# A change to a kernel

A Trainium2 kernel in Tile. Each change is traced through the code before it is run; then its result is given, and at the end why.

## The inputs

From the reference program:

~~~python
D_MODEL = 2048
BATCH = 1
SEQ = 512
DEPTH = 1
CHUNK = 64
N_META = 16
QB = 128
N_BUCKETS = 32
MAX_DISTANCE = 128
A_HEADS = 8
A_HEAD_DIM = 128
KV_RANK = 256
IDX_HEADS = 16
IDX_DIM = 64
TOPK_MAX = 256
B_HEADS = 8
B_QK_DIM = 64
B_V_DIM = 128
A_WIDTH = A_HEADS * A_HEAD_DIM
B_WIDTH = B_HEADS * B_V_DIM
IN_SIZES = (A_WIDTH, KV_RANK, A_WIDTH, IDX_HEADS * IDX_DIM, IDX_DIM, IDX_HEADS,
            2 * B_HEADS * B_QK_DIM, 2 * B_HEADS * B_QK_DIM, B_WIDTH, B_WIDTH,
            D_MODEL, D_MODEL)
IN_WIDTH = (3 * A_WIDTH + KV_RANK + IDX_HEADS * IDX_DIM + IDX_DIM + IDX_HEADS
            - A_WIDTH + 4 * B_HEADS * B_QK_DIM + 2 * B_WIDTH + 2 * D_MODEL)
EPS = 1e-6
kernel_name = "chunk_causal_dsa_diffattn_gated_hybrid"
_drawn_inputs = setup_inputs
def setup_inputs(seed: int = 0) -> dict:
    key = jax.random.key(seed)
    ks = jax.random.split(key, 18)
    f32 = jnp.float32
    nrm = lambda k, shape, s: jax.random.normal(k, shape, f32) * s
    L = DEPTH
    return {
        "x": nrm(ks[0], (BATCH, SEQ, D_MODEL), 1.0),
        "meta_tokens": nrm(ks[1], (N_META, D_MODEL), 1.0),
        "rel_bias": nrm(ks[2], (N_BUCKETS, A_HEADS + B_HEADS), 0.5),
        "pre_norm_w": 1.0 + nrm(ks[3], (L, D_MODEL), 0.02),
        "w_in": nrm(ks[4], (L, D_MODEL, IN_WIDTH), D_MODEL ** -0.5),
        "kv_norm_w": 1.0 + nrm(ks[5], (L, KV_RANK), 0.02),
        "w_uk": nrm(ks[6], (L, KV_RANK, A_HEADS, A_HEAD_DIM), KV_RANK ** -0.5),
        "w_uv": nrm(ks[7], (L, KV_RANK, A_HEADS, A_HEAD_DIM), KV_RANK ** -0.5),
        "idx_k_norm_w": 1.0 + nrm(ks[8], (L, IDX_DIM), 0.02),
        "idx_k_norm_b": nrm(ks[9], (L, IDX_DIM), 0.02),
        "diff_lambda": nrm(ks[10], (L, 4, B_QK_DIM), 0.1),
        "diff_subln_w": 1.0 + nrm(ks[11], (L, B_V_DIM), 0.02),
        "w_o_a": nrm(ks[12], (L, A_WIDTH, D_MODEL), A_WIDTH ** -0.5),
        "w_o_b": nrm(ks[13], (L, B_WIDTH, D_MODEL), B_WIDTH ** -0.5),
        "w_out": nrm(ks[14], (L, D_MODEL, D_MODEL), D_MODEL ** -0.5),
        "post_norm_w": 1.0 + nrm(ks[15], (L, D_MODEL), 0.02),
    }
def setup_inputs(seed=0):
    import zlib
    import numpy as np
    out = dict(_drawn_inputs(seed))
    spreads = {}
    factors = {'kv_norm_w': 8.0,
     'idx_k_norm_w': 4.185,
     'idx_k_norm_b': 4.735,
     'diff_subln_w': 3.893,
     'post_norm_w': 3.881}
    for name, (base, spread) in spreads.items():
        noise = np.random.default_rng([zlib.crc32(name.encode()), seed]).standard_normal(out[name].shape)
        drawn = base * np.exp(spread * noise) if base else spread * noise
        out[name] = __import__('jax').numpy.asarray(drawn.astype(out[name].dtype))
    for name, factor in factors.items():
        out[name] = (out[name] * factor).astype(out[name].dtype)
    return out
~~~

## The kernel

This version passes the check below. Parts that the changes do not touch are left out, as marked.

~~~python
from contextlib import ExitStack
import numpy as np
import concourse.bass as bass
# ... lines 4 to 9 stand in the diff
F16 = mybir.dt.float16
BF16 = mybir.dt.bfloat16
I32 = mybir.dt.int32
AF = mybir.ActivationFunctionType
ALU = mybir.AluOpType
AX = mybir.AxisListType
PSUM = bass.MemoryType.PSUM
P = 128
D = 2048
KT = D // P
NM = 16
SEQ = 512
T = NM + SEQ
TH = T // 2
NH = 8
NIH = 16
NB = SEQ // P
NKB = [NM + P * (b + 1) for b in range(NB)]
# ... lines 28 to 34 left out
NF = 656
# ... lines 36 to 41 left out
TILES = ([("ckv", j, OFF_CKV + P * j) for j in range(2)] + [("ik", 0, OFF_IK)]
         + [("iq", j, OFF_IQ + P * j) for j in range(8)]
         + [(n, h, o + P * h) for h in range(NH)
            for n, o in (("qb", OFF_QB), ("kb", OFF_KB), ("vb", OFF_VB))]
         + [("qa", h, OFF_QA + P * h) for h in range(NH)]
         + [("za", h, OFF_ZA + P * h) for h in range(NH)]
# ... lines 48 to 55 stand in the diff
TIDX = {(n, j): i - NFIRST for i, (n, j, _) in enumerate(TILES)}
def f32(ap):
    return ap.bitcast(F32)
@with_exitstack
def layer_kernel(ctx, tc, xt_d, xn_d, cols_d, w0_d, wi_d, wkv_d, wo_d, wout_d, lam_d, post_d,
                 oh_d, rb_d, out_d):
    nc = tc.nc
    fscr = nc.dram_tensor("bias_by_distance", [NIH, NF], F32, kind="Internal")
    frep = nc.dram_tensor("bias_rows", [NIH, P, NF], F32, kind="Internal")
    HB = [P, 512]
    uscr = [nc.dram_tensor(f"u{k}_f32", HB, F32, kind="Internal").ap() for k in range(KT)]
    oscr = [nc.dram_tensor(f"o{i}_f32", HB, F32, kind="Internal").ap() for i in range(2 * NH)]
    gscr = [nc.dram_tensor(f"og{i}_f32", HB, F32, kind="Internal").ap() for i in range(2 * NH)]
    sscr = [[nc.dram_tensor(f"sg{a}_{c}", HB, F32, kind="Internal").ap() for c in range(KT)] for a in range(2)]
    tscr = [nc.dram_tensor(f"wout_t{i + 1}", [8, P, 1024], F32, kind="Internal").ap() for i in range(4)]
    msq = nc.dram_tensor("o_sumsq", [NH, 512], F32, kind="Internal").ap()
    rsq = nc.dram_tensor("o_rstd", [NH, 512], F32, kind="Internal").ap()
    const = ctx.enter_context(tc.tile_pool(name="const", bufs=1))
    wpool = ctx.enter_context(tc.tile_pool(name="wpool", bufs=2))
    opool = ctx.enter_context(tc.tile_pool(name="opool", bufs=1))
    upool = ctx.enter_context(tc.tile_pool(name="upool", bufs=1))
    ps = ctx.enter_context(tc.tile_pool(name="ps", bufs=4, space=PSUM))
    ident = const.tile([P, P], F32, name="ident")
    make_identity(nc, ident)
    ones = const.tile([P, P], F32, name="ones")
    nc.vector.memset(ones, 1.0)
    eps = const.tile([P, 1], F32, name="eps")
    nc.vector.memset(eps, EPS)
    cols = const.tile([P, 21], F32, name="cols")
# ... lines 85 to 94 stand in the diff
    uH, uL = [None] * KT, [None] * KT
    def psum():
        return ps.tile([P, 512], F32, tag="a", name="acc")
    def squares(src, dst):
        junk = wpool.tile([P, 1024], BF16, tag="junk", name="junk", bufs=1)
        n = 1
        for x in src.shape[1:]:
            n *= x
# ... lines 103 to 122 stand in the diff
        if slots is not None:
            return split_parts(raw, slots)
        hi = wpool.tile(shape, F32R, tag="hi", name="hi", bufs=2)
        nc.scalar.copy(hi, raw)
        lo = wpool.tile(shape, F32R, tag="lo", name="lo", bufs=2)
        nc.vector.tensor_sub(lo, raw, f32(hi))
        return hi, lo
    def split_parts(raw, slots):
        parts = [pool.tile([P, 512], F32R, tag=tag, name="wt") for pool, tag in slots]
        for i in range(2):
            nc.scalar.copy(parts[i], raw[:, i, :])
            nc.vector.tensor_sub(parts[2 + i], raw[:, i, :], f32(parts[i]))
        return parts[:2], parts[2:]
# ... lines 136 to 154 stand in the diff
            k = slice(8 * hf, 8 * hf + 8)
            split16(self.hi[:, k], self.lo[:, k], self.raw[hf], self.s)
    units = {"todo": [], "now": [], "use": None}
    def advance(hf):
        q = units["now"]
        if hf == 0:
# ... lines 161 to 190 stand in the diff
            e = q[state["pos"]]
            spare = state["spare"][e[2] % 2] if e[0] == "out" and e[2] % 4 >= 2 else None
            state["ready"].append((e[:3],) + convert(e[3], e[4], spare))
            state["pos"] += 1
    def weights(n, j, hf):
        prefetch(4 if n == "out" else 2)
        key, hi, lo = state["ready"].pop(0)
        assert key == (n, j, hf), (key, (n, j, hf))
        return hi, lo
    wt = {"next": 0, "loaded": []}
    def wt_load(pool, tags):
        k, n = divmod(wt["next"], 2)
        wt["next"] += 1
        t = []
        for tag, (ci, di) in zip(tags, ((0, 0), (0, 1), (1, 0), (1, 1))):
            t.append(pool.tile(HB, F32, tag=tag, name="wt"))
            d = nc.sync.dma_start(t[-1], wout_d[ci, di, k, :, 512 * n:512 * n + 512])
            tc.keep_in_program_order(d)
        wt["loaded"].append((k, n, t))
# ... lines 210 to 218 left out
    def proj_iq(j):
        acc = psum()
        for hf in range(2):
            hi, lo = weights("iq", j, hf)
            for k in range(8):
                kk = 8 * hf + k
# ... lines 225 to 227 left out
    def proj_q(n, j):
        acc = psum()
        for hf in range(2):
            w = advance(hf)
            assert w.key == (n, j)
            for kk in range(8 * hf, 8 * hf + 8):
                mm3(acc, w.hi[:, kk], w.lo[:, kk], uH[kk][:, NM:T], uL[kk][:, NM:T],
                    kk == 0, kk == KT - 1)
            yield acc, w.un
    def proj_kv(n, j):
        acc = [psum(), psum()]
        for hf in range(2):
# ... lines 240 to 248 left out
        nc.scalar.activation(dst, ssq, AF.Sqrt, bias=eps, scale=1.0 / n)
# ... lines 250 to 253 left out
    keep = attn.enter_context(tc.tile_pool(name="keep", bufs=1))
    SC = [keep.tile([P, NKB[b]], F32, name=f"sc{b}") for b in range(NB)]
# ... lines 256 to 270 left out
    prep = ExitStack()
    pp = prep.enter_context(tc.tile_pool(name="prep", bufs=1))
    xT = [opool.tile([P, T], F32, tag=f"o{k}", name=f"x{k}") for k in range(KT)]
    def first_weights(kp, c0, c1):
        raw = wpool.tile([P, 2, 3 * P], F32, tag="raw", name="raw3", bufs=4)[:, :, :c1 - c0]
# ... lines 276 to 333 left out
    for r in range(2):
        c = wide_f32(12 + r, "ckv")
        nc.vector.tensor_mul(split2(c), halves(pc[r]), split2(rstd))
        ckv.append(c)
    nat = pp.tile([P, NB + 1, P], F32, name="nat")
    ikn = nat[:, :, :64]
    st = pp.tile([P, NB + 1], F32, name="st")
    stb = st.unsqueeze(2).to_broadcast([P, NB + 1, 64])
    sqc = pp.tile([P, T], F32, tag="sq", name="sqc", bufs=3)
    sqd = pp.tile([P, T], F32, tag="sq", name="sqd", bufs=3)
    rkv = wide_f32(10, "rkv")
    def side0():
        pa, pb = psum(), psum()
        for b in range(NB):
            nc.tensor.transpose(pa[:, b * P:(b + 1) * P], ikT[:, NM + b * P:NM + (b + 1) * P], ident)
        nc.tensor.transpose(pb[:NM, :P], ikT[:, :NM], ident)
        nc.gpsimd.memset(nat[:, NB, :], 0.0)
        nc.vector.tensor_copy(nat[:, :NB, :].rearrange("p a b -> p (a b)"), pa)
        nc.scalar.copy(nat[:NM, NB, :], pb[:NM, :P])
        nc.vector.tensor_scalar(iwn, nat[:, :NB, 64:80], IW_SCALE, None, op0=ALU.mult)
# ... lines 354 to 360 stand in the diff
        for d in (64, 0):
            nc.vector.tensor_tensor(nat[:, :, d:d + 64], ikn, stb, ALU.mult)
    def side1():
        lg = lgt()
        for b in range(NB):
            nc.tensor.transpose(lg[:, 0, b * P:(b + 1) * P], nat[:, b, :], ident)
        nc.tensor.transpose(lg[:, 1, :P], nat[:, NB, :], ident)
        nc.scalar.activation(ikT[:, NM:T], lg[:, 0, :], AF.Identity, scale=cols[:, 18:19], bias=cols[:, 19:20])
        nc.scalar.activation(ikT[:, :NM], lg[:, 1, :NM], AF.Identity, scale=cols[:, 18:19], bias=cols[:, 19:20])
        nc.scalar.copy(IKH, ikT)
        nc.vector.tensor_sub(IKL, ikT, f32(IKH))
        nc.scalar.activation(sqc, ckv[0], AF.Square)
        nc.scalar.activation(sqd, ckv[1], AF.Square)
        nc.gpsimd.tensor_add(sqc, sqc, sqd)
    def side2():
        pk = lgt()
        for t in range(2):
            nc.tensor.matmul(pk[:, t, :TH], ones, sqc[:, t * TH:(t + 1) * TH], start=True, stop=True)
        nc.scalar.activation(split2(rkv), halves(pk), AF.Sqrt, bias=eps, scale=1.0 / 256)
        nc.vector.reciprocal(rkv, rkv)
        for r in range(2):
            nc.vector.scalar_tensor_tensor(ckv[r], ckv[r], cols[:, 16 + r:17 + r], rkv,
                                           op0=ALU.mult, op1=ALU.mult)
# ... lines 384 to 413 stand in the diff
        u = upool.tile([P, 2, T], F16, tag=f"u{k}", name=f"u{k}")
        uH[k], uL[k] = u[:, 0], u[:, 1]
        split16(uH[k], uL[k], xT[k], gs[:, k:k + 1])
    piq = [psum(), psum()]
    nxt = [first_weights(kp, 3 * P, 5 * P) for kp in range(2)]
    for kp in range(KT // 2):
        hi, lo = nxt.pop(0)
        if kp + 2 < KT // 2:
            nxt.append(first_weights(kp + 2, 3 * P, 5 * P))
# ... lines 423 to 426 left out
        if kp == 1:
            u_scale()
        if kp == 2:
            side0()
        if kp == 5:
# ... lines 432 to 442 stand in the diff
    nc.scalar.activation(ldot, ldot, AF.Exp)
    nlam = pp.tile([P, 1], F32, name="nlam")
    nc.vector.tensor_sub(nlam, ldot[:, 1:2], ldot[:, 0:1])
    nc.vector.tensor_scalar(nlam, nlam, -LAM_INIT, None, op0=ALU.add)
    nc.vector.memset(pscale[:, 0:1], 1.0)
    nc.vector.tensor_copy(pscale[:, 1:2], nlam)
    prep.close()
    def stack64(psrc, scale, qpool, tag, bufs):
        q1 = qpool.tile([P, 512], F32R, tag=tag, name="q1", bufs=bufs)
        q2 = qpool.tile([P, 512], F32R, tag=tag, name="q2", bufs=bufs)
        a, b = (scale, scale) if isinstance(scale, float) else (scale[:64], scale[64:])
        nc.scalar.activation(q1[:64], psrc[:64], AF.Copy, scale=a)
        nc.scalar.activation(q2[64:], psrc[64:], AF.Copy, scale=b)
        nc.vector.scalar_tensor_tensor(q1[64:], psrc[:64], a, f32(q1[:64]),
                                       op0=ALU.mult, op1=ALU.subtract)
        nc.vector.scalar_tensor_tensor(q2[:64], psrc[64:], b, f32(q2[64:]),
                                       op0=ALU.mult, op1=ALU.subtract)
# ... lines 460 to 489 left out
    for j in range(8):
        if j < 2:
            acc = piq[j]
        else:
            for acc in proj_iq(j):
                for _ in range(NORMAL.pop(0)):
                    normalise(KN.pop(0))
                scores(*pend.pop(0))
            if j == 6:
                first_units([(n, h) for h in range(NH) for n in ("qb", "kb", "vb")]
                            + [("qa", h) for h in range(NH)] + [("za", h) for h in range(NDIRECT)])
            for h in BIAS_ORDER[:3] if j < 7 else BIAS_ORDER:
                nc.sync.dma_start(frep.ap()[h], bass.AP(tensor=fscr, offset=h * NF, ap=[[0, P], [1, NF]]))
            del BIAS_ORDER[:3]
        q1, q2 = stack64(acc, 1.0, ip, "qs", 6)
        pend += [(q1, 2 * j), (q2, 2 * j + 1)]
    for p_ in pend:
        scores(*p_)
# ... lines 508 to 513 stand in the diff
    ap_ = attn.enter_context(tc.tile_pool(name="attn", bufs=1))
    def topk_ops():
        for b in range(NB):
            n = NKB[b]
            yield lambda b=b, n=n: nc.vector.memset(SC[b][:64, n - 64:n], DENIED)
            full, rest = divmod(TOPK, 8)
            for r in range(full + (rest > 0)):
                def rnd(b=b, r=r):
                    m8 = ap_.tile([P, 8], F32, tag="mx", name="m8", bufs=MXB)
                    nc.vector.max(m8, SC[b])
# ... lines 524 to 526 left out
                    nc.vector.match_replace(SC[b], m8, SC[b], TAKEN)
                yield rnd
            yield lambda b=b: nc.vector.tensor_scalar(SC[b], SC[b], -3.0e38, NEG, op0=ALU.is_gt, op1=ALU.mult)
# ... lines 530 to 534 left out
        for _ in range(n):
# ... lines 536 to 555 left out
    def softmax(srcs, bias, dst, mx, z):
        at = 0
# ... lines 558 to 567 left out
        nc.scalar.activation(dst, dst, AF.Exp, bias=mx, accum_out=z)
    def p_tiles():
        return [ap_.tile([P, NKB[b]], F32, tag=f"pr{b}", name=f"pr{b}") for b in range(NB)]
    def pv_steps(pr, VH, VL, VM, done):
        def tpose(out, b, s):
            nc.tensor.transpose(out, pr[b][:, s], ident)
        def tr():
            groups = [[(3, 3), (0, 0), (0, 1), (0, 2)], [(0, 3), (1, 1), (1, 2), (1, 3)],
                      [(2, 2), (2, 3)]]
            at = 1
            for g in groups:
# ... lines 579 to 581 left out
                src = pt[:, :len(g) * P]
# ... lines 583 to 602 left out
    def b_attend(h, q, kk, vt):
        q1, q2 = q
        Vn = {}
        pr = p_tiles()
# ... lines 607 to 619 left out
        def blk(b):
# ... lines 621 to 624 left out
            dst = [pr[b], ap_.tile([P, T], F32, tag="p2", name="p2", bufs=4)[:, :n]]
            for m, qm in ((0, q1), (1, q2)):
                qs = qm[:, b * P:(b + 1) * P]
                src = []
                for s in [slice(0, NLB[b])] if b < 3 else [slice(0, TH), slice(TH, T)]:
                    lg = bank1()
                    mm2(lg[:, :s.stop - s.start], qs, kk[m][0][:, s], kk[m][1][:, s])
                    src.append(lg[:, :n if b < 3 else TH])
                softmax(src, gb, dst[m], mx[:, 2 * m:2 * m + 2], z[:, m:m + 1])
            nc.vector.reciprocal(z, z)
            nc.vector.tensor_mul(z, z, pscale)
            nc.vector.tensor_scalar(dst[0], dst[0], z[:, 0:1], None, op0=ALU.mult)
            nc.vector.scalar_tensor_tensor(dst[0], dst[1], z[:, 1:2], dst[0], op0=ALU.mult, op1=ALU.add)
        def done(o):
            ob = opool.tile(HB, F32, tag=f"o{h % 2}", name="ob")
            nc.scalar.copy(ob, o)
            nc.sync.dma_start(oscr[NH + h], ob)
            sq = opool.tile(HB, F32, tag=f"o{2 + h % 2}", name="sqo")
            nc.scalar.activation(sq, ob, AF.Square)
            pm = psum()
            nc.tensor.matmul(pm[:1], ones[:, :1], sq, start=True, stop=True)
            row = opool.tile(HB, F32, tag=f"o{4 + h % 2}", name="row")
            nc.scalar.copy(row[:1], pm[:1])
            nc.sync.dma_start(msq[h:h + 1], row[:1])
        def vsel(key):
            return lambda kt: Vn[key][:, kt, :]
# ... lines 651 to 669 stand in the diff
        for i, n in enumerate(("wuk", "wuv")):
            raw = ap_.tile([P, 2, 256], F32, tag="raw2", name="raw2", bufs=2)
            nc.sync.dma_start(raw, wkv_d[j, :, i])
            hi, lo = [ap_.tile([P, 2, 256], F32R, tag=n + x, name=n + x) for x in "hl"]
            nc.scalar.copy(hi, raw)
            nc.vector.tensor_sub(lo, raw, f32(hi))
            small[n, j] = hi, lo
    def a_keys(j):
        hi, lo = small.pop(("wuk", j))
        ks = []
        for i in range(2):
            kh = ap_.tile([P, T], F32R, tag="kk", name="kah", bufs=6)
            kl = ap_.tile([P, T], F32R, tag="kk", name="kal", bufs=6)
            for t in range(2):
                s = slice(TH * t, TH * t + TH)
                acc = psum()
                for r in range(2):
                    mm3(acc[:, :TH], hi[:, r, i * P:(i + 1) * P], lo[:, r, i * P:(i + 1) * P],
# ... lines 688 to 710 left out
    def a_attend(h, q, kk, v):
        qh, ql = q
        kh, kl = kk
        pr = p_tiles()
        g = bias_tile(h)
        def blk(b):
            mx = ap_.tile([P, 8], F32, tag="mx", name="mx", bufs=MXB)
            n = NKB[b]
            gm = ap_.tile([P, T], F32, tag="p2", name="gm", bufs=4)
# ... lines 720 to 722 left out
            src = []
# ... lines 724 to 740 left out
        for _ in range(n):
            if pending:
                pending.pop(0)()
    for h in range(NH):
        for acc, un in proj_q("qb", h):
            step(2 if len(pending) == 7 else 1)
            run_topk(TK.pop(0))
        q = stack64(acc, un, ap_, "q", 4)
        for i in range(2 if h else 0):
            wt_load(opool, [f"o{6 + 4 * ((h + i) % 2) + x}" for x in range(4)])
        for acc, un in proj_kv("kb", h):
            step()
            run_topk(TK.pop(0))
        kk = kstack(acc, un)
        if h == NH - 1:
# ... lines 756 to 758 left out
        for acc, un in proj_kv("vb", h):
            step()
            run_topk(TK.pop(0))
        vt = ap_.tile([P, T], F32, tag="vt", name="vt", bufs=1)
        for t in range(2):
            nc.scalar.activation(vt[:, t * TH:(t + 1) * TH], acc[t][:, :TH], AF.Copy, scale=un)
# ... lines 765 to 776 stand in the diff
        nc.vector.tensor_sub(tt[1], ub[:, 256:], tt[0])
        nc.gpsimd.tensor_sub(tt[3], ub[:, :256], tt[1])
        for i, t in ((0, t0), (2, t1)):
            hl = opool.tile([P, 2, 512], F16, tag=f"o{2 * k + i // 2}", name="tu")
            nc.scalar.copy(hl[:, 0], t)
# ... lines 782 to 789 stand in the diff
        step(len(pending) - 2)
        for acc, un in proj_q("qa", h):
            step()
        una = wpool.tile([P, 1], F32, tag="una", name="una", bufs=2)
        nc.vector.tensor_scalar(una, un, A_SCALE, None, op0=ALU.mult)
        qh = ap_.tile([P, 512], F32R, tag="q", name="qh", bufs=4)
        ql = ap_.tile([P, 512], F32R, tag="q", name="ql", bufs=4)
        nc.scalar.activation(qh, acc, AF.Copy, scale=una)
        nc.vector.scalar_tensor_tensor(ql, acc, una, f32(qh), op0=ALU.mult, op1=ALU.subtract)
        if h % 2 == 0:
            vs = a_values(h // 2)
# ... lines 801 to 808 stand in the diff
        for acc, un in proj_q("za", h):
            step()
        early.append((acc, un))
    attn.close()
    ps2 = ctx.enter_context(tc.tile_pool(name="ps2", bufs=4, space=PSUM))
    FACT = {1: ("A11", "B11"), 2: ("A12", "B21"), 3: ("S4", "B22"), 4: ("A22", "T4"),
            5: ("S1", "T1"), 6: ("S2", "T2"), 7: ("S3", "T3")}
    cnt = {"bank": 0, "conv": 0}
    def bank():
        pp_, tag = ((ps2, "b"), (ps, "a"))[cnt["bank"] % 2]
        cnt["bank"] += 1
        return pp_.tile([P, 512], F32, tag=tag, name="acc")
    class Pair:
        CHAIN = {1: "x", 6: "x", 7: "x", 4: "x", 5: "z", 3: "z", 2: "y"}
        def __init__(self, pool, load, con):
            self.pool, self.load, self.con = pool, load, con
# ... lines 825 to 835 stand in the diff
        def mm(self, i):
            c = self.CHAIN[i]
            if c not in self.bank:
                self.bank[c] = bank()[:, :256]
                first = True
            else:
                first = False
            acc = self.bank[c]
            hi, lo = self.w[FACT[i][0]]
            for k in range(8):
                bH, bL = u_opnd(FACT[i][1], k)
                last = k == 7 and i in (4, 3, 2)
                for x, (a, b) in enumerate(((hi, bH), (hi, bL), (lo, bH))):
                    nc.tensor.matmul(acc, a[:, k, :], b, start=first and k == 0 and x == 0,
                                     stop=last and x == 2, skip_group_check=True)
            v = self.v
            if i in (1, 5, 6):
                nc.scalar.copy(self.q(i), acc)
            elif i == 2:
                self.con.tiles()
                nc.vector.tensor_add(self.con.r[0][:, :256], acc, v[1])
            elif i == 7:
                nc.vector.tensor_add(self.con.r[1][:, 256:], acc, v[5])
            elif i == 3:
                nc.vector.tensor_add(self.con.r[0][:, 256:], acc, v[6])
                r = self.con.r[0]
                nc.scalar.activation(r, r, self.con.func, scale=self.un)
                self.con.end(0)
            elif i == 4:
                r = self.con.r[1]
# ... lines 866 to 898 stand in the diff
    def wide(nm, bufs=5):
        return zp.tile(HB, F32, tag="r", name=nm, bufs=bufs)
    rv = zp.tile([P, 32], F32, name="rv")
    nc.sync.dma_start(rv, msq.rearrange("h (a b) -> (h a) b", b=32))
    rstd_cols(rv, rv, P)
    nc.sync.dma_start(rsq.rearrange("h (a b) -> (h a) b", b=32), rv)
    def load_o(i):
        o = wide("o")
        nc.sync.dma_start(o, oscr[i])
        if i >= NH:
            r = wide("rb")
            nc.sync.dma_start(r, bass.AP(tensor=rsq.tensor, offset=rsq.offset + (i - NH) * 512,
# ... lines 911 to 917 stand in the diff
        else:
            nc.vector.scalar_tensor_tensor(sz, o, gsub, sz, op0=ALU.mult, op1=ALU.mult)
        squares(sz, ogq[:, i:i + 1])
        nc.sync.dma_start(gscr[i], sz)
    def u_opnd(bn, k):
        if bn[0] == "T":
# ... lines 924 to 934 stand in the diff
            split16(*pr.w[nm], pr.r[nm], pr.s)
        return prep
    def summed(nm, eng, x, op, y, tag):
        def prep(pr):
            t = zp.tile([P, 8, P], F32, tag=tag, name=nm)
            eng.tensor_tensor(t, pr.r[x], pr.r[y], op)
            pr.r[nm] = t
        return prep
    def chain(*fs):
        def prep(pr):
            for f in fs:
                f(pr)
        return prep
    PREP = {1: direct("A11"), 2: direct("A12"), 4: direct("A22"),
            5: chain(summed("S1", nc.vector, "A21", ALU.add, "A22", "s1"), direct("S1")),
            6: chain(summed("S2", nc.vector, "S1", ALU.subtract, "A11", "s2"), direct("S2")),
            7: chain(summed("S3", nc.vector, "A11", ALU.subtract, "A21", "s34"), direct("S3")),
            3: chain(summed("S4", nc.vector, "A12", ALU.subtract, "S2", "s34"), direct("S4"))}
# ... lines 953 to 960 stand in the diff
    class Gate:
        def __init__(self, func, end, begin=None):
            self.func, self.begin, self.end = func, begin, lambda x: end(x, self)
        def tiles(self):
            self.r = wide("r0"), wide("r1")
            if self.begin is not None:
                self.o = self.begin()
    pairs = []
    for i in list(range(NDIRECT, NH, 2)) + list(range(NH, 2 * NH, 2)):
        def end(x, d, i=i):
            gate_o(i + x, d.o[x], d.r[x])
        n, c0 = ("za", i) if i < NH else ("zb", i - NH)
        pairs.append(Pair(lambda: zp, u_loader(n, c0), Gate(AF.Silu, end, lambda i=i: [load_o(i), load_o(i + 1)])))
    for c in range(0, KT, 2):
        for ab, n in enumerate(("ga", "gb")):
# ... lines 976 to 1006 stand in the diff
                hl = ogs[i][0].tile([P, 2, 512], F16, tag=ogs[i][1], name="og")
                split16(hl[:, 0], hl[:, 1], g[:, y], OGS[i // NH][:, 0:1])
                OG[i] = (hl[:, 0], hl[:, 1])
    wo_todo = [(c, ab) for c in range(KT) for ab in range(2)]
    wo_now = []
    def wo_load():
        if wo_todo:
# ... lines 1014 to 1028 stand in the diff
    def wo_start():
        for _ in range(3):
            wo_load()
# ... lines 1032 to 1039 stand in the diff
    yg = ExitStack()
    yp = yg.enter_context(tc.tile_pool(name="yp", bufs=1))
    def load_sg(c):
        t = []
        for ab in range(2):
            t.append(yp.tile(HB, F32, tag="sg", name="sg", bufs=6))
            nc.sync.dma_start(t[ab], sscr[ab][c])
# ... lines 1047 to 1051 left out
    def mix_sums(k):
        lo, hi = mixf[k], mixf[k + 8]
        a11, a21, a12, a22 = lo[:, :256], lo[:, 256:], hi[:, :256], hi[:, 256:]
        sa, sb = [e[0].tile([P, 512], F32, tag=e[1], name="sm") for e in (xp[k], xp[8 + k])]
        s1, s2, s3, s4 = sa[:, :256], sa[:, 256:], sb[:, :256], sb[:, 256:]
        nc.vector.tensor_add(s1, a21, a22)
# ... lines 1058 to 1063 left out
        for _ in range(min(n, len(mtodo))):
# ... lines 1065 to 1077 left out
        for ab in range(2):
# ... lines 1079 to 1115 left out
        nc.scalar.activation(junk, c, AF.Square, accum_out=ss[:, b, n:n + 1])
# ... lines 1117 to 1182 left out
        accs = [[pool.tile([P, 512], F32, tag=tag, name="acc") for _ in range(2)] for _ in range(2)]
# ... lines 1184 to 1210 left out
def _layout(inp):
    a = {k: np.asarray(v) for k, v in inp.items()}
    f = np.float32
    stream = np.concatenate([a["meta_tokens"], a["x"][0]], axis=0)
# ... lines 1215 to 1225 left out
    for i, (n, _, c0) in enumerate(TILES[NFIRST:]):
# ... lines 1227 to 1241 left out
def kernel(**inputs):
# ... lines 1243 to 1249 left out
    for name in _INS:
        arr = np.ascontiguousarray(laid[name])
        arrays[f"in_{name}_dram"] = arr
        args.append(nc.dram_tensor(f"in_{name}_dram", arr.shape, _mybir.dt.from_np(arr.dtype),
                                   kind="ExternalInput").ap())
    for i, (shape, dtype) in enumerate(_OUTS):
        dt = _mybir.dt.from_np(np.dtype(dtype))
        args.append(nc.dram_tensor(f"out_{i}_dram", shape, dt, kind="ExternalOutput").ap())
# ... lines 1258 to 1261 left out
~~~

## The check

Each version is built for the chip and then run in the instruction-level simulator with its race detector on. The run must end, and the outputs must be finite and agree with the reference within bounds. A version can fail by a data race, a semaphore race, a deadlock, NaN or inf, wrong values, a read of memory that it has not written, or a refusal by the build. The simulator fills memory that was never written with NaN and refuses most reads of bytes that still belong to an earlier tile. Tile gives a tile its slot at its first write; tiles of one tag take their slots in the order in which the code first writes them, while other ready work may be reordered; a deadlock over slots is found when the kernel is built.

## Change 1, to the kernel above

~~~diff
--- before.py
+++ after.py
@@ -4,6 +4,7 @@
 import concourse.tile as tile
 from concourse import mybir
 from concourse.masks import make_identity
+from concourse import bass_isa
 from concourse._compat import with_exitstack
 F32 = mybir.dt.float32
 F32R = mybir.dt.float32r
@@ -48,8 +49,8 @@
          + [("zb", h, OFF_ZB + P * h) for h in range(NH)]
          + [(n, c, o + P * c) for c in range(KT) for n, o in (("ga", OFF_GA), ("gb", OFF_GB))])
 NFIRST = 5
-BOUND = 2.0 ** -28
-UBOUND = 2.0 ** -15
+EXP1 = 2.0 ** 23
+SFIELD, UFIELD = 203.0, 51.0
 MBUF = 10
 NDIRECT = 4
 OUT_ORDER = (1, 2, 6, 7, 5, 3, 4)
@@ -85,10 +86,6 @@
     nc.scalar.dma_start(cols, cols_d)
     gsub = const.tile([P, 1], F32, name="gsub")
     nc.vector.tensor_scalar(gsub, cols[:, 20:21], 1.0 - LAM_INIT, None, op0=ALU.mult)
-    bsum = const.tile([P, P], BF16, name="bsum")
-    nc.vector.memset(bsum, BOUND)
-    usum = const.tile([P, P], BF16, name="usum")
-    nc.vector.memset(usum, UBOUND)
     pscale = const.tile([P, 2], F32, name="pscale")
     gs = const.tile([P, KT], F32, name="gs")
     uexp = const.tile([P, 2], F32, name="uexp")
@@ -103,20 +100,25 @@
         j = junk[:, :n]
         if len(src.shape) == 3:
             j = j.rearrange("p (a b) -> p a b", a=src.shape[1])
-        with nc.allow_low_precision("a bound on the largest element"):
-            nc.scalar.activation(j, src, AF.Square, accum_out=dst)
-    def power_of_two(ssq, n, exps, mat, bank_):
-        r = bank_()
-        for i in range(n):
-            nc.tensor.matmul(r[:, :1], mat, ssq[:, i:i + 1], start=i == 0, stop=i == n - 1)
-        e = wpool.tile([P, 4], I32, tag="exp", name="exp", bufs=3)
-        nc.vector.tensor_scalar(e[:, 0:1], r[:, :1].bitcast(I32), 24, None, op0=ALU.logical_shift_right)
-        nc.vector.tensor_scalar(e[:, 1:2], e[:, 0:1], -1.0, 189.0, op0=ALU.mult, op1=ALU.add)
-        nc.vector.tensor_scalar(e[:, 2:3], e[:, 0:1], exps, None, op0=ALU.add)
+        nc.scalar.activation(j, src, AF.Square, accum_out=dst)
+    def over_rows(ssq):
+        r = wpool.tile([P, 16], F32, tag="rows", name="rows", bufs=4)[:, :ssq.shape[1]]
+        nc.gpsimd.partition_all_reduce(r, ssq, P, bass_isa.ReduceOp.max)
+        return r
+    def power_of_two(r, exps):
+        e = wpool.tile([P, 2], F32, tag="exp", name="exp", bufs=3)
+        if r.shape[1] > 1:
+            nc.vector.tensor_reduce(e[:, 0:1], r, AX.X, ALU.max)
+            r = e[:, 0:1]
+        t = e[:, 1:2].bitcast(I32)
+        nc.vector.tensor_scalar(t, r.bitcast(I32), 24, 23, op0=ALU.logical_shift_right, op1=ALU.logical_shift_left)
         sc = wpool.tile([P, 2], I32, tag="scale", name="scale", bufs=6)
-        nc.vector.tensor_scalar(sc, e[:, 1:3], 23, None, op0=ALU.logical_shift_left)
+        nc.vector.tensor_scalar(sc[:, 0:1], t, -1.0, SFIELD * EXP1, op0=ALU.mult, op1=ALU.add)
+        nc.vector.tensor_scalar(sc[:, 1:2], t, exps, None, op0=ALU.add)
         f = sc.bitcast(F32)
         return f[:, 0:1], f[:, 1:2]
+    def exps_with(dst, un, less=0.0):
+        nc.vector.tensor_scalar(dst, un.bitcast(I32), (UFIELD - 127.0 - less) * EXP1, None, op0=ALU.add)
     def convert(src, shape, slots=None):
         raw = (wpool if slots is None else state["rawpool"]).tile(shape, F32, tag="raw", name="raw", bufs=4 if slots is None else 2)
         nc.sync.dma_start(raw, src)
@@ -136,19 +138,24 @@
     def split16(hi, lo, src, s):
         nc.scalar.activation(hi, src, AF.Copy, scale=s)
         nc.vector.scalar_tensor_tensor(lo, src, s, hi, op0=ALU.mult, op1=ALU.subtract)
+    def raw_tile():
+        state["raws"] += 1
+        if state["raws"] % 3 == 0 and "rawx" in state:
+            return state["rawx"].tile([P, 8, P], F32, tag="rawx", name="raw", bufs=2)
+        return wpool.tile([P, 8, P], F32, tag="raw", name="raw", bufs=4)
     class Unit:
         def __init__(self, n, j):
-            self.key, self.raw, self.s = (n, j), [], None
+            self.key, self.raw = (n, j), []
+            self.ssq = wpool.tile([P, 2], F32, tag="ssq", name="ssq", bufs=4)
             for hf in range(2):
-                self.raw.append(wpool.tile([P, 8, P], F32, tag="raw", name="raw", bufs=4))
+                self.raw.append(raw_tile())
                 nc.sync.dma_start(self.raw[-1], wi_d[TIDX[n, j], :, 8 * hf:8 * hf + 8, :])
-        def bound(self):
-            self.ssq = wpool.tile([P, 4], BF16, tag="ssq", name="ssq", bufs=4)
-            for hf in range(2):
-                squares(self.raw[hf], self.ssq[:, hf:hf + 1])
+        def bound(self, hf):
+            squares(self.raw[hf], self.ssq[:, hf:hf + 1])
+            if hf == 1:
+                self.rows = over_rows(self.ssq)
         def scale(self):
-            self.s, self.un = power_of_two(self.ssq, 2, uexp[:, 1:2] if self.key[0] == "qb" else uexp[:, 0:1],
-                                           bsum, psum)
+            self.s, self.un = power_of_two(self.rows, uexp[:, 1:2] if self.key[0] == "qb" else uexp[:, 0:1])
             self.hi = wpool.tile([P, KT, P], F16, tag="hi", name="hi", bufs=2)
             self.lo = wpool.tile([P, KT, P], F16, tag="lo", name="lo", bufs=2)
         def split(self, hf):
@@ -161,30 +168,31 @@
             units["use"] = q.pop(0)
             if q:
                 q[0].scale()
-                q[0].split(0)
-            if units["todo"]:
-                q.append(Unit(*units["todo"].pop(0)))
-        else:
-            if q:
-                q[0].split(1)
-            if len(q) > 1:
-                q[1].bound()
+        if q:
+            q[0].split(hf)
+        if len(q) > 1:
+            q[1].bound(hf)
+        if hf == 0 and units["todo"]:
+            q.append(Unit(*units["todo"].pop(0)))
         return units["use"]
     def first_units(todo):
         units["todo"] = list(todo)
         a = Unit(*units["todo"].pop(0))
-        a.bound()
-        units["now"] = [a, Unit(*units["todo"].pop(0))]
+        a.bound(0)
+        a.bound(1)
+        b = Unit(*units["todo"].pop(0))
+        units["now"] = [a, b]
         a.scale()
         a.split(0)
         a.split(1)
-        units["now"][1].bound()
+        b.bound(0)
+        b.bound(1)
     stream = [("iq", j, hf, wi_d[TIDX["iq", j], :, 8 * hf:8 * hf + 8, :], [P, 8, P])
               for j in range(2, 8) for hf in range(2)]
     wsrc = {1: wout_d[0, 0], 2: wout_d[1, 0], 3: wout_d[1, 1], 4: tscr[3], 5: tscr[0], 6: tscr[1], 7: tscr[2]}
     ystream = [("out", i, k, wsrc[i][k].rearrange("p (a b) -> p a b", a=2), [P, 2, 512])
                 for i in OUT_ORDER for k in range(8)]
-    state = {"pos": 0, "ready": [], "stream": stream}
+    state = {"raws": 0, "pos": 0, "ready": [], "stream": stream}
     def prefetch(n):
         q = state["stream"]
         while len(state["ready"]) < n and state["pos"] < len(q):
@@ -354,7 +362,7 @@
         nc.vector.tensor_reduce(st, ikn, AX.X, ALU.add)
         nc.vector.tensor_scalar(st, st, 1.0 / 64, None, op0=ALU.mult)
         nc.vector.tensor_tensor(ikn, ikn, stb, ALU.subtract)
-        sqi = pp.tile([P, NB + 1, 64], F32, name="sqi")
+        sqi = SC[3][:, :(NB + 1) * 64].rearrange("p (a b) -> p a b", b=64)
         nc.vector.tensor_mul(sqi, ikn, ikn)
         nc.vector.tensor_reduce(st, sqi, AX.X, ALU.add)
         rstd_cols(st, st, 64)
@@ -384,30 +392,25 @@
             nc.scalar.copy(ckH[r], ckv[r])
             nc.vector.tensor_sub(ckL[r], ckv[r], f32(ckH[r]))
     def bias_rows():
-        oh = pp.tile([32, NF], F32, name="oh")
-        nc.scalar.dma_start(oh, oh_d)
-        rb = pp.tile([32, NIH], F32, name="rb")
+        oh = [SC[2 + t][:32, :NF // 2] for t in range(2)]
+        rb = SC[1][:32, :NIH]
         nc.scalar.dma_start(rb, rb_d)
         pf = lgt()
         for t in range(2):
-            nc.tensor.matmul(pf[:NIH, t, :NF // 2], rb, oh[:, t * NF // 2:(t + 1) * NF // 2],
-                             start=True, stop=True)
+            nc.scalar.dma_start(oh[t], oh_d[:, t * NF // 2:(t + 1) * NF // 2])
+            nc.tensor.matmul(pf[:NIH, t, :NF // 2], rb, oh[t], start=True, stop=True)
         fsb = pp.tile([NIH, NF], F32, name="fsb")
         nc.vector.tensor_copy(split2(fsb), pf[:NIH, :, :NF // 2])
         nc.scalar.dma_start(fscr.ap(), fsb)
     def u_scale():
-        g2 = pp.tile([P, KT], BF16, name="g2")
-        gsum = pp.tile([P, 1], BF16, name="gsum")
-        with nc.allow_low_precision("a bound on the largest element"):
-            nc.scalar.activation(g2, cols[:, :KT], AF.Square, accum_out=gsum)
-        zero = pp.tile([P, 1], F32, name="zero")
-        nc.vector.memset(zero, 65.0)
-        s, un = power_of_two(gsum, 1, zero, usum, psum)
+        g2 = pp.tile([P, KT], F32, name="g2")
+        gsum = pp.tile([P, 1], F32, name="gsum")
+        nc.scalar.activation(g2, cols[:, :KT], AF.Square, accum_out=gsum)
+        nc.vector.tensor_scalar(gsum, gsum, 4.0 * D, None, op0=ALU.mult)
+        s, un = power_of_two(over_rows(gsum), UFIELD * EXP1)
         nc.vector.tensor_scalar(gs, cols[:, :KT], s, None, op0=ALU.mult)
-        ue = pp.tile([P, 1], I32, name="ue")
-        nc.vector.tensor_scalar(ue, un.bitcast(I32), 23, None, op0=ALU.logical_shift_right)
-        nc.vector.tensor_scalar(uexp[:, 0:1], ue, 65.0 - 127.0, None, op0=ALU.add)
-        nc.vector.tensor_scalar(uexp[:, 1:2], ue, 65.0 - 127.0 - 3.0, None, op0=ALU.add)
+        exps_with(uexp[:, 0:1], un)
+        exps_with(uexp[:, 1:2], un, 3.0)
     def normalise(k):
         (nc.vector if k % 5 == 0 else nc.gpsimd).tensor_mul(xT[k], xT[k], rstd)
         nc.scalar.dma_start(uscr[k], xT[k][:, NM:T])
@@ -432,11 +435,11 @@
             bias_rows()
     side1()
     side2()
-    lamb = pp.tile([P, 4, 64], F32, name="lamb")
-    nc.scalar.dma_start(lamb.rearrange("p a b -> p (a b)"),
+    lamb = SC[1][:, :256].rearrange("p (a b) -> p a b", b=64)
+    nc.scalar.dma_start(SC[1][:, :256],
                         bass.AP(tensor=lam_d.tensor, offset=lam_d.offset, ap=[[0, P], [1, 256]]))
     ldot = pp.tile([P, 2], F32, name="ldot")
-    lj = pp.tile([P, 64], F32, name="lj")
+    lj = SC[0][:, :64]
     for i in range(2):
         nc.vector.tensor_tensor_reduce(lj, lamb[:, 2 * i, :], lamb[:, 2 * i + 1, :], 1.0, 0.0,
                                        ALU.mult, ALU.add, ldot[:, i:i + 1])
@@ -508,6 +511,9 @@
     idx.close()
     xg.close()
     lgs.close()
+    rawx = ExitStack()
+    state["rawx"] = rawx.enter_context(tc.tile_pool(name="rawx", bufs=1, side="right"))
+    units["now"].append(Unit(*units["todo"].pop(0)))
     lg1 = attn.enter_context(tc.tile_pool(name="lg1", bufs=4, space=PSUM))
     def bank1():
         return lg1.tile([P, 512], F32, tag="s", name="s")
@@ -651,19 +657,16 @@
         return ([vprep] + [lambda b=b: blk(b) for b in range(NB)]
                 + pv_steps(pr, vsel("h"), vsel("l"), lambda: VS[h % 4], done))
     def kstack(acc, un):
-        out = []
-        for m in range(2):
-            hs, os_ = slice(64 * m, 64 * m + 64), slice(64 - 64 * m, 128 - 64 * m)
-            kh = ap_.tile([P, T], F32R, tag="kk", name="kh", bufs=6)
-            kl = ap_.tile([P, T], F32R, tag="kk", name="kl", bufs=6)
-            for t in range(2):
-                s = slice(TH * t, TH * t + TH)
+        out = [[ap_.tile([P, T], F32R, tag="kk", name=n, bufs=6) for n in ("kh", "kl")] for _ in range(2)]
+        for t in range(2):
+            s = slice(TH * t, TH * t + TH)
+            for m, (kh, kl) in enumerate(out):
+                hs, os_ = slice(64 * m, 64 * m + 64), slice(64 - 64 * m, 128 - 64 * m)
                 nc.scalar.activation(kh[hs, s], acc[t][hs, :TH], AF.Copy, scale=un[hs])
                 nc.scalar.activation(kh[os_, s], acc[t][hs, :TH], AF.Copy, scale=un[hs])
                 for d in (hs, os_):
                     nc.vector.scalar_tensor_tensor(kl[d, s], acc[t][hs, :TH], un[hs], f32(kh[hs, s]),
                                                    op0=ALU.mult, op1=ALU.subtract)
-            out.append((kh, kl))
         return out
     small = {}
     def small_weights(j):
@@ -765,12 +768,11 @@
         step(len(pending))
         pending = b_attend(h, q, kk, vt)
     TS = {}
-    def t_prep(k, stage):
-        ua, ub, t0, t1 = [stage(x) for x in ("ua", "ub", "ta", "tb")]
+    def t_prep(k, ua, ub, t0, t1):
         nc.sync.dma_start(ua, uscr[k])
         nc.sync.dma_start(ub, uscr[k + 8])
-        nc.scalar.activation(ua, ua, AF.Copy, scale=gs[:, k:k + 1])
-        nc.scalar.activation(ub, ub, AF.Copy, scale=gs[:, k + 8:k + 9])
+        nc.vector.tensor_scalar(ua, ua, gs[:, k:k + 1], None, op0=ALU.mult)
+        nc.vector.tensor_scalar(ub, ub, gs[:, k + 8:k + 9], None, op0=ALU.mult)
         tt = [t0[:, :256], t0[:, 256:], t1[:, :256], t1[:, 256:]]
         nc.vector.tensor_sub(tt[0], ua[:, 256:], ua[:, :256])
         nc.gpsimd.tensor_sub(tt[2], ub[:, 256:], ua[:, 256:])
@@ -782,8 +784,10 @@
             nc.vector.tensor_sub(hl[:, 1], t, hl[:, 0])
             for x in range(2):
                 TS[f"T{i + x + 1}", k] = [hl[:, y, 256 * x:256 * x + 256] for y in range(2)]
+    def t_stage(k):
+        o = [opool.tile(HB, F32, tag=f"o{x}", name="ts") for x in ([], [14, 15], [12, 13, 14, 15])[(k < 7) + (k < 6)]]
+        return o + [ap_.tile([P, T], F32, tag="p2", name="ts", bufs=4)[:, :512] for _ in range(4 - len(o))]
     run_topk(1000)
-    TEARLY = {3: 1, 4: 2, 5: 3}
     for h in range(NH):
         if h % 2 == 0:
             ks = a_keys(h // 2)
@@ -801,8 +805,8 @@
             if h < NH - 2:
                 small_weights(h // 2 + 1)
         pending = a_attend(h, (qh, ql), ks[h % 2], vs[h % 2])
-        if h in TEARLY:
-            t_prep(TEARLY[h], lambda nm: ap_.tile([P, T], F32, tag="p2", name=nm, bufs=4)[:, :512])
+        if h < NH - 1:
+            t_prep(h + 1, *t_stage(h + 1))
     step(len(pending) - 2)
     early = []
     for h in range(2):
@@ -825,11 +829,13 @@
             self.w, self.v, self.bank = {}, {}, {}
         def fetch(self):
             self.r = self.load()
-            self.ssq = wpool.tile([P, 4], BF16, tag="ssq", name="ssq", bufs=4)
+            self.ssq = wpool.tile([P, 4], F32, tag="ssq4", name="ssq", bufs=3)
         def bound(self, x):
             squares(self.r[QUADS[x]], self.ssq[:, x:x + 1])
+            if x == 3:
+                self.rows = over_rows(self.ssq)
         def scale(self):
-            self.s, self.un = power_of_two(self.ssq, 4, uexp[:, 0:1], bsum, bank)
+            self.s, self.un = power_of_two(self.rows, uexp[:, 0:1])
         def q(self, nm):
             self.v[nm] = self.pool().tile([P, 256], F32, tag="q", name=f"q{nm}", bufs=5)
             return self.v[nm]
@@ -866,33 +872,39 @@
                 nc.scalar.activation(r[:, 256:], r[:, 256:], self.con.func, scale=self.un)
                 nc.scalar.activation(r[:, :256], acc, self.con.func, scale=self.un)
                 self.con.end(1)
-    ORDER = (1, 5, 6, 2, 7, 3, 4)
-    QUADS = ("A11", "A21", "A22", "A12")
-    def run_pairs(pairs, hooks=None, ahead=3):
-        todo = [(pr, i) for pr in pairs for i in ORDER]
-        def prep(n):
-            if n < len(todo):
-                PREP[todo[n][1]](todo[n][0])
-        for x in range(2):
-            pairs[x].fetch()
-        for x in range(4):
-            pairs[0].bound(x)
-        pairs[0].scale()
-        for n in range(ahead):
-            prep(n)
-        for n, (pr, i) in enumerate(todo):
-            x, g = divmod(n, 7)
-            if g == 4:
-                if x + 1 < len(pairs):
-                    pairs[x + 1].scale()
-                if x + 2 < len(pairs):
-                    pairs[x + 2].fetch()
-            prep(n + ahead)
-            if g < 4 and x + 1 < len(pairs):
-                pairs[x + 1].bound(g)
-            for f in (hooks or {}).get(n - len(todo), ()):
-                f()
-            pr.mm(i)
+    QUADS = ("A11", "A21", "A12", "A22")
+    FIRST, ORDER = (1, 2, 5, 6, 3, 7), (1, 5, 0, 6, 2, 3, 7)
+    class Run:
+        def __init__(self, pairs, ahead=3):
+            self.pairs, self.ahead = pairs, ahead
+            self.todo = [(0, i) for i in FIRST]
+            for x in range(1, len(pairs)):
+                self.todo += [(x, i) if i else (x - 1, 4) for i in ORDER]
+            self.todo.append((len(pairs) - 1, 4))
+            self.begin = {x: self.todo.index((x, 1)) for x in range(len(pairs))}
+            self.at = {}
+            for x in range(len(pairs)):
+                b = self.begin[x]
+                if x >= 2:
+                    self.at.setdefault(self.begin[x - 1] - 2, []).append(pairs[x].fetch)
+                if x >= 1:
+                    for y in range(4):
+                        self.at.setdefault(b - 8 + y, []).append(lambda x=x, y=y: pairs[x].bound(y))
+                    self.at.setdefault(b - 4, []).append(pairs[x].scale)
+        def prep(self, n):
+            if n < len(self.todo):
+                PREP[self.todo[n][1]](self.pairs[self.todo[n][0]])
+        def run(self, hooks=None):
+            for n in range(-2, 0):
+                for f in self.at.get(n, ()):
+                    f()
+            for n, (x, i) in enumerate(self.todo):
+                for f in self.at.get(n, ()):
+                    f()
+                self.prep(n + self.ahead)
+                for f in (hooks or {}).get(n - len(self.todo), ()):
+                    f()
+                self.pairs[x].mm(i)
     ogpool = ctx.enter_context(tc.tile_pool(name="ogpool", bufs=1))
     zg = ExitStack()
     zp = zg.enter_context(tc.tile_pool(name="zp", bufs=1))
@@ -911,7 +923,7 @@
                                          ap=[[0, P], [1, 512]]))
             nc.gpsimd.tensor_mul(o, o, r)
         return o
-    ogq = zp.tile([P, 2 * NH], BF16, name="ogq")
+    ogq = zp.tile([P, 2 * NH], F32, name="ogq")
     def gate_o(i, o, sz):
         if i < NH:
             nc.vector.tensor_mul(sz, sz, o)
@@ -924,11 +936,6 @@
             return TS[bn, k]
         kk, c = {"B11": (k, 0), "B21": (k + 8, 0), "B22": (k + 8, 256)}[bn]
         return uH[kk][:, NM + c:NM + c + 256], uL[kk][:, NM + c:NM + c + 256]
-    tk = [4, 5, 6, 7, 0]
-    for h in range(2, NDIRECT):
-        for acc, un in proj_q("za", h):
-            t_prep(tk.pop(0), wide)
-        early.append((acc, un))
     def direct(nm):
         def prep(pr):
             pr.w[nm] = [zp.tile([P, 8, P], F16, tag=x, name=x, bufs=5) for x in ("wh", "wl")]
@@ -953,8 +960,9 @@
     def u_loader(n, c0):
         def load():
             r = {}
-            for x, (nm, c, hf) in enumerate((("A11", c0, 0), ("A21", c0 + 1, 0), ("A22", c0 + 1, 1), ("A12", c0, 1))):
-                r[nm] = (wpool if x < 2 else zp).tile([P, 8, P], F32, tag="raw", name="raw", bufs=4)
+            for nm, c, hf in (("A11", c0, 0), ("A21", c0 + 1, 0), ("A12", c0, 1), ("A22", c0 + 1, 1)):
+                r[nm] = zp.tile([P, 8, P], F32, tag="a22", name="raw", bufs=3) if nm == "A22" else \
+                    raw_tile()
                 nc.sync.dma_start(r[nm], wi_d[TIDX[n, c], :, 8 * hf:8 * hf + 8, :])
             return r
         return load
@@ -976,31 +984,42 @@
             def end(x, d, c=c, ab=ab):
                 nc.scalar.dma_start(sscr[ab][c + x], d.r[x])
             pairs.append(Pair(lambda: zp, u_loader(n, c), Gate(AF.Sigmoid, end)))
-    for k in tk:
-        t_prep(k, wide)
-    for h in range(NDIRECT):
+    zg_run = Run(pairs)
+    def gate_direct(h):
         o = load_o(h)
         sz = wide("sz")
         nc.scalar.activation(sz, early[h][0], AF.Silu, scale=early[h][1])
         gate_o(h, o, sz)
+    t_prep(0, *[wide("ts") for _ in range(4)])
+    for h in range(2, NDIRECT):
+        for hf, (acc, un) in enumerate(proj_q("za", h)):
+            if h == 2:
+                pairs[hf].fetch()
+                gate_direct(hf)
+            elif hf == 0:
+                for y in range(4):
+                    pairs[0].bound(y)
+            else:
+                pairs[0].scale()
+                for n in range(zg_run.ahead):
+                    zg_run.prep(n)
+        early.append((acc, un))
+    for h in range(2, NDIRECT):
+        gate_direct(h)
     uk = [(upool, f"u{k}") for k in range(KT)]
     op = [(opool, f"o{k}") for k in range(KT)]
     ogs = [(ogpool, f"og{k}") for k in range(KT)]
     OG, OGS = {}, {}
     def og_scale():
         for ab in range(2):
-            zero = const.tile([P, 1], F32, name=f"zero{ab}")
-            nc.vector.memset(zero, 65.0)
-            s, un = power_of_two(ogq[:, ab * NH:ab * NH + NH], NH, zero, bsum, bank)
+            s, un = power_of_two(over_rows(ogq[:, ab * NH:ab * NH + NH]), UFIELD * EXP1)
             keep2 = const.tile([P, 2], F32, name=f"ogscale{ab}")
             nc.vector.tensor_copy(keep2[:, 0:1], s)
-            ue = wpool.tile([P, 1], I32, tag="ue", name="ue")
-            nc.vector.tensor_scalar(ue, un.bitcast(I32), 23, None, op0=ALU.logical_shift_right)
-            nc.vector.tensor_scalar(keep2[:, 1:2], ue, 65.0 - 127.0, None, op0=ALU.add)
+            exps_with(keep2[:, 1:2], un)
             OGS[ab] = keep2
     def early_og(x0, x1):
         for x in range(x0, x1, 2):
-            g = zp.tile([P, 2, 512], F32, tag="raw", name="og2", bufs=4)
+            g = zp.tile([P, 2, 512], F32, tag="a22", name="og2", bufs=3)
             for y in range(2):
                 i = x + y
                 nc.sync.dma_start(g[:, y], gscr[i])
@@ -1014,15 +1033,16 @@
             c, ab = wo_todo.pop(0)
             raw = wpool.tile([P, 8, P], F32, tag="raw", name="raw", bufs=4)
             nc.sync.dma_start(raw, wo_d[ab, c])
-            ssq = wpool.tile([P, 4], BF16, tag="ssq", name="ssq", bufs=4)
+            ssq = wpool.tile([P, 2], F32, tag="ssq", name="ssq", bufs=4)[:, :1]
             wo_now.append([(c, ab), raw, ssq, None])
     def wo_bound(x):
         if len(wo_now) > x:
-            squares(wo_now[x][1], wo_now[x][2][:, 0:1])
+            squares(wo_now[x][1], wo_now[x][2])
+            wo_now[x][2] = over_rows(wo_now[x][2])
     def wo_split(x):
         if len(wo_now) > x:
             (c, ab), raw, ssq, _ = wo_now[x]
-            s, un = power_of_two(ssq, 1, OGS[ab][:, 1:2], bsum, bank)
+            s, un = power_of_two(ssq, OGS[ab][:, 1:2])
             hl = [wpool.tile([P, 8, P], F16, tag=x, name=x, bufs=2) for x in ("hi", "lo")]
             split16(*hl, raw, s)
             wo_now[x][3] = hl + [un]
@@ -1032,8 +1052,9 @@
         wo_bound(0)
         wo_bound(1)
         wo_split(0)
-    run_pairs(pairs, hooks={-30: [og_scale], -5: [lambda: early_og(0, 8)], -3: [wo_start, lambda: early_og(8, 16)]})
+    zg_run.run(hooks={-30: [og_scale], -5: [lambda: early_og(0, 8)], -3: [wo_start, lambda: early_og(8, 16)]})
     zg.close()
+    rawx.close()
     xpool = ctx.enter_context(tc.tile_pool(name="xpool", bufs=1))
     mp = ctx.enter_context(tc.tile_pool(name="mp", bufs=1))
     xp = [(xpool, f"x{k}") for k in range(KT)]
~~~

### Trace

1. Hunks in order.
 - Import of `bass_isa`; constants `EXP1`, `SFIELD`, `UFIELD` replace the bounds; `bsum` and `usum` go.
 - `squares`, `over_rows`, `power_of_two`, `exps_with`: PSUM matmul sums become a GpSimd max; tags `rows`, `exp`, `scale`.
 - `raw_tile`, `Unit`, `advance`, `first_units`: a third unit in flight, pool `rawx`.
 - `sqi`, `oh`, `rb`, `lamb`, `lj` move into `SC`.
 - `u_scale` in F32.
 - `kstack` loops swapped.
 - `t_prep`/`t_stage`: opool tags `o12` to `o15` and `p2`.
 - `Pair`, `Run`: new order, tags `ssq4`, `a22`.
 - Direct gates 0 and 1 move into the `za` loop; `og_scale`, `early_og`, `wo_*` adapted; `rawx.close()`.

2. Exponent arithmetic. `t` is `(bits >> 24) << 23`, both ops logical, int32 in and out, so raw bits are kept. With eh the halved exponent, `sc[:, 0:1]` is `203*2^23 - eh*2^23` and `sc[:, 1:2]` is `eh*2^23 + exps`. Do these lose bits in fp32? Every value is a small integer times 2^23 and below 2^31, so each is exact. Old code: the 2^-28 factor took 14 off eh, giving 189-(eh-14) = 203-eh and 65+eh-14 = eh+51. The constants agree. `exps_with` gives un_u + (51-127), the old 65-127 shifted by the same 14; `less=3.0` keeps the qb factor. For u, 2^-15 against 2^-28 is 2^13 = `4.0 * D`. It agrees.

3. Does a smaller bound overflow fp16? The max over rows of a row's sum still bounds each squared element. For r in [1,2), eh = 63 and s = 2^(76-63) = 2^13, so an element is at most 1.41*8192 = 11585. For r in [2,4), eh = 64, s = 2^12, at most 8192. `S4` combines four quadrants: at most 46341, below 65504. The u bound carries a factor of two to spare, so four-term T values stay near 23170. No inf arises.

4. Operands of `over_rows`. Unit `ssq` is `[P, 2]`, both columns written by `bound(0)` and `bound(1)` before the reduce; `ssq4` has four columns, reduced at `x == 3`; `wo` takes `[:, :1]`. All operands are SBUF F32, legal on GpSimd, which has no PSUM access by the Trainium skill's PSUM page. That engine is also where the GPSIMD page places partition reductions. With a single column, `e[:, 0:1]` is unwritten but also unread, since `r` stays the rows slice. The accumulators are now F32, so removing `allow_low_precision` leaves no low-precision accumulator in these lines.

5. `advance`. After `first_units` `now` = [a, b]; the line after `lgs.close()` appends c. First trip hf 0: use a, q = [b, c], b is scaled and split(0), c gets bound(0), d appended. hf 1: b.split(1), c.bound(1), which makes `rows`. Next trip: use b, c.scale reads `rows`; d is bound. Each unit is bound once per half before its scale. Last: after the pop q is empty and both guards skip. Closed.

6. Raw slots. Counts: a 1,2 and b 3,4 all in wpool, since `rawx` is absent; c is 5 (wpool), 6 (rawx); d 7, 8 (wpool). wpool then wants b0, b1, c0, d0, d1: five for four slots. Does d1 deadlock? It needs b0, whose last read is `split(0)`, written before the append, and b's `hi` slot waits only on finished iq or a matmuls. It closes. Later any six consecutive counts hold two multiples of three and four others, exactly 2 and 4 slots.

7. SC borrowing. Widths are 144, 272, 400, 528. `sqi` takes 320 of SC[3]; `oh` 328 of SC[2] and SC[3] on 32 partitions; `rb` 16 and `lamb` 256 of SC[1]; `lj` 64 of SC[0]. All fit. They are written before being read, and Tile orders reuse. The printed `scores` calls come only in the later j loop and in the `pend` loop after it. Whether lines 256 to 270 initialise SC earlier is left out.

8. `kstack`. First writes go kh0, kl0, kh1, kl1, the allocation order. With six slots and four held by the previous head, two must be released: steps before it are 2+1+1+1 = 5, covering `vprep` and four `blk`. All readers of the old kk are already written.

9. `t_stage`. k < 6 uses o12 to o15 and no `p2`; k = 6 uses o14, o15 and two `p2`; k = 7 four `p2`. Outputs are o2k, o2k+1: k = 5 gives o10, o11; k = 6 gives o12, o13, not its stage; k = 7 gives o14, o15. At h = 0, B head 7's `done` may still hold o3: `step(len(pending) - 2)` plus two steps in `proj_q` finish it before `t_prep(1)`. `a_attend`'s closures run later and take `p2` after `t_prep` was written. Which opool tags the A store uses is left out; k = 0, with tags o0 and o1, is still done after `attn.close()`.

10. `Run`. FIRST fills indices 0 to 5; begin[1] = 6, (0,4) is 8, begin[2] = 13. Pair 2 fetches at n = 4; preps through 6 are written by then, and the last reads of pair 0's A11, A21, A12 are within preps 0 to 5, so its raw slots return. A22 is read at prep 8, n = 5; three `a22` slots suffice, since pair 3 fetches at 11. Pair 1: bounds at -2, -1, 0, 1, scale at 2, prep(6) at 3. The negative trips are run by the first loop. Last: 22 pairs, 154 items; (21,4) is 153.

11. Strassen order. 2 calls `tiles()` before 3 and 7 in both orders; 6 precedes 3, so S2 exists for S4 and v6 for the add; 5 precedes 7. Chain x is 1, 6, 7, 4, chain z 5, 3; stops on 4, 3, 2 remain last. Prior pair's 4 sits between the next pair's 5 and 6, in its own bank, before the next `tiles()`. `wh`/`wl` hold at most four of five.

12. Early gates. At h = 2 `early` holds za0 and za1, whose unit scales are written; the A stores were finished by two early `proj_q` loops after `step(len(pending) - 2)`. Pair 0 is bound at h = 3 hf 0, scaled and prepped 0 to 2 at hf 1, while `Run.run` starts with `prep(3)`. PSUM tag `a` holds at most za0 to za3. No gap.

13. Tail. `og_scale` at n = 124; the last gated pair 5 finishes at 43, so all 16 `ogq` columns are written. `early_og` at 149 needs `a22` while pair 21 keeps one until 150; slots come from a free pool, and two are free. `wo_start` at 151 follows prep(152), the last raw reader. `rawx.close()` follows its last use.

14. Space. `rawx` adds 8 KiB during attention on the side opened after `idx`, `xg` and `lgs` close; the total cannot be formed from the printed lines.

15. Weighing. No fault follows from the printed lines. The riskiest new accesses are raw slots shared over two pools, closed by the reads preceding `pairs[x].fetch` in step 10, and opool reuse by `t_stage`, closed by the disjoint tags of step 9. The remaining risks are space and unseen users of opool and SC. A pass is forecast.

Verdict before the run: it passes the check (chance of passing: 75 in 100).

### Result

The version passed the check.

## Why change 1 passed

A near version deadlocked:

~~~text
DeadlockException: Deadlock detected!
Tile raw_1575 (needed by I-1576, InstDMACopy from kernel.py::124) is waiting for a slot of tag 'raw' (without tag= or offset=, a tile's tag is its name) of pool 'wpool' (bufs=4); all of that tag's slots are held by raw_1532, raw_1534, raw_1537, raw_1539.
If the tiles on a line above must be live at the same time, raise bufs= for their tag or give some of them another tag.
  line 1275, in kernel: with _tile.TileContext(nc) as tc:
~~~

From that version to this one:

~~~diff
--- before.py
+++ after.py
@@ -178,11 +178,14 @@
     def first_units(todo):
         units["todo"] = list(todo)
-        a, b, c = units["now"] = [Unit(*units["todo"].pop(0)) for _ in range(3)]
-        for u in (a, b):
-            u.bound(0)
-            u.bound(1)
+        a = Unit(*units["todo"].pop(0))
+        a.bound(0)
+        a.bound(1)
+        b = Unit(*units["todo"].pop(0))
+        units["now"] = [a, b]
         a.scale()
         a.split(0)
         a.split(1)
+        b.bound(0)
+        b.bound(1)
     stream = [("iq", j, hf, wi_d[TIDX["iq", j], :, 8 * hf:8 * hf + 8, :], [P, 8, P])
               for j in range(2, 8) for hf in range(2)]
@@ -511,4 +514,5 @@
     rawx = ExitStack()
     state["rawx"] = rawx.enter_context(tc.tile_pool(name="rawx", bufs=1, side="right"))
+    units["now"].append(Unit(*units["todo"].pop(0)))
     lg1 = attn.enter_context(tc.tile_pool(name="lg1", bufs=4, space=PSUM))
     def bank1():
~~~

The easiest place to break is wpool's tag `raw`, with `bufs=4`, while the last iq weights are still to be converted. `first_units` runs at `j == 6`, when half 0 of iq 7 is already converted by `prefetch(2)` and half 1 is not. Units a and b take four slots. `a.split(0)` and `a.split(1)` return two, b keeps two, and `convert` has room. Only after `lgs.close()` does `units["now"].append(Unit(*units["todo"].pop(0)))` create c, with `state["rawx"]` set so that count 6 goes there.

The near version built a, b and c inside `first_units`, before `state["rawx"]` is set, so all six tiles came from wpool. Once a's slots return, c takes them, so the four holders `raw_1532, raw_1534, raw_1537, raw_1539` are b and c: the tag serves its tiles in order of first write, and the tile that waits comes after c's. The waiting DMA, `kernel.py::124`, counts to `nc.sync.dma_start(raw, src)` in `convert`: iq 7, half 1. b's splits are written later, in `advance`, and b's `hi` comes after that half's `hi` in the same tag, so neither side can move. The deciding rule, slots per tag handed out in order of first write, comes from the statement of Tile under "The check" and agrees with the message. The kernel before the change also made only two units there. The near version gives no program, so nothing reaches a chip.

The trace in hindsight. The forecast was right. Steps 5 and 6 carry it: c is appended only after `lgs.close()`, and counts 3 to 8, from b to d, give five wpool requests, with d1 served by b0 after `split(0)`. The counts in steps 2, 3 and 8 to 13 recompute. Step 6 left out the other user of the tag, `convert` for iq 7 half 1, which is the request that deadlocked in the near version. It named finished iq matmuls only for `hi`. The pass settles the space doubt of step 14 and, for the simulator, the left-out users of SC and opool in steps 7 and 9. Those two steps rested partly on lines not printed.

To carry over. When a change allocates a prefetched unit earlier or later, count every user of its pool tag still to be written, other helpers included, and check that the holders' last reads do not depend on those later requests.
